# A change to a kernel

A Trainium2 kernel in raw Bass. Each change is traced through the code before it is run; then its result is given, and at the end why.

## The inputs

From the reference program:

~~~python
D_MODEL = 1024
BATCH = 1
SEQ = 256
DEPTH = 1
N_META = 16
BLOCK_Q = 128
EPS = 1e-6
MLA_HEADS = 8
MLA_Q_RANK = 256
MLA_KV_RANK = 256
MLA_NOPE_DIM = 64
MLA_ROPE_DIM = 32
MLA_V_DIM = 64
MLA_QK_DIM = MLA_NOPE_DIM + MLA_ROPE_DIM
ROPE_THETA = 10000.0
DIFF_HEADS = 4
DIFF_HEAD_DIM = 64
DIFF_V_DIM = 2 * DIFF_HEAD_DIM
DIFF_QK_WIDTH = DIFF_HEADS * 2 * DIFF_HEAD_DIM
DIFF_V_WIDTH = DIFF_HEADS * DIFF_V_DIM
NUM_BUCKETS = 32
MAX_DISTANCE = 128
_S1 = MLA_Q_RANK
_S2 = _S1 + MLA_KV_RANK
_S3 = _S2 + MLA_ROPE_DIM
_S4 = _S3 + DIFF_QK_WIDTH
_S5 = _S4 + DIFF_QK_WIDTH
IN_WIDTH = _S5 + DIFF_V_WIDTH
IN_SPLITS = (_S1, _S2, _S3, _S4, _S5)
MIX_WIDTH = MLA_HEADS * MLA_V_DIM + DIFF_V_WIDTH
PEER_HEADS = 8
PEER_N_KEYS = 128
PEER_N_EXPERTS = PEER_N_KEYS * PEER_N_KEYS
PEER_TOPK = 16
PEER_QUERY_DIM = 256
PEER_SUBKEY_DIM = PEER_QUERY_DIM // 2
PEER_CHUNK = 128
MEM_LEN = 256
HEAD_DIM = 64
CONV_CH = D_MODEL // 4
MOBA_WIDTH = D_MODEL // 2
GLA_WIDTH = D_MODEL // 4
def setup_inputs(seed=0):
    out = dict(first_inputs(seed))
    for name, value in second_inputs(seed + 1).items():
        if name != "x":
            out[name + "_2"] = value
    return out
def setup_inputs(seed=0):
    import zlib
    import numpy as np
    out = dict(_drawn_inputs(seed))
    spreads = {}
    factors = {'mla_q_norm': 5.27,
     'mla_kv_norm': 4.521,
     'mla_qk_norm_q': 5.222,
     'mla_qk_norm_k': 5.171,
     'sc_conv_b_2': 6.914,
     'gla_b_gate_2': 8.0,
     'gla_norm_g_2': 4.787,
     'norm_xattn_g_2': 8.0,
     'norm_mem_g_2': 8.0,
     'ffn_conv_b_2': 27.752,
     'norm_ffn_g_2': 8.0}
    for name, (base, spread) in spreads.items():
        noise = np.random.default_rng([zlib.crc32(name.encode()), seed]).standard_normal(out[name].shape)
        drawn = base * np.exp(spread * noise) if base else spread * noise
        out[name] = __import__('jax').numpy.asarray(drawn.astype(out[name].dtype))
    for name, factor in factors.items():
        out[name] = (out[name] * factor).astype(out[name].dtype)
    return out
~~~

## The kernel

This version passes the check below. Parts that the changes do not touch are left out, as marked.

~~~python
from contextlib import ExitStack
import math
import numpy as np
import concourse.bass as bass
from concourse import mybir
F32 = mybir.dt.float32
F32R = mybir.dt.float32r
BF16 = mybir.dt.bfloat16
U32 = mybir.dt.uint32
ALU = mybir.AluOpType
ACT = mybir.ActivationFunctionType
AX = mybir.AxisListType
P = 128
D = 1024
KT = D // P
NQ = 256
N_META = 16
# ... lines 18 to 20 left out
RING = 4
LOADS_AHEAD = RING + 2
QK, NOPE, ROPE, HEADS = 96, 64, 32, 8
# ... lines 24 to 27 left out
LINE = FAR + NQ + 1
PH, NKEYS, TOPK = 8, 128, 16
EARLY = 100
SOFT_AT = 5
EARLY_G = NQ // 4
MH, GH, GDK, GDV, CHUNK = 8, 4, 32, 64, 64
# ... lines 34 to 36 left out
FT = -(-FF // P)
B_IN = 0
B_MEM = B_IN + 17
B_OUT = B_MEM + 4
B_QUERY = B_OUT + KT
B_EARLY = B_QUERY + 4 * PH
B_BESIDE = B_QUERY + 2 * PH + EARLY - EARLY_G
B_V = B_QUERY + 2 * PH + EARLY
# ... lines 45 to 73 left out
class At:
    def __init__(self, first, i=0, stride=0):
        self.first, self.i, self.stride = first, i, stride
    def plus(self, k):
        return At(self.first + k, self.i, self.stride)
    def mod(self, m):
        assert self.stride % m == 0
        return self.first % m
    def div(self, m):
        assert self.stride % m == 0
        return self.value(self.first // m, self.stride // m)
    def value(self, first=None, stride=None):
        first = self.first if first is None else first
        stride = self.stride if stride is None else stride
        return first + self.i * stride if stride else first
def build(nc, dram):
    ctx = ExitStack()
    with ctx:
        def sb(name, shape, dt=F32):
            return ctx.enter_context(nc.sbuf_tensor(name, shape, dt))
        sems = {}
        def sem(name):
            if name not in sems:
                sems[name] = ctx.enter_context(nc.semaphore(name))
            return sems[name]
# ... lines 99 to 102 left out
        res = sb("res", [P, KT, NQ])
# ... lines 104 to 106 left out
        eps = sb("eps", [P, 8])
        kv_mem = sb("kv_mem", [P, RING, NQ])
        a_out = kv_mem
        route_t = sb("route_t", [P, 3, NQ])
        marks = route_t[:, :, :].rearrange("p a b -> p (a b)").bitcast(BF16).rearrange("p (m a b) -> p m a b", m=3, a=4)
        work = sb("work", [P, 2, 2, 4, P])
        h_op = sb("h_op", [P, 2, 2, NQ], F32R)
        big = sb("big", [P, NKEYS * NQ])
        ps = ctx.enter_context(nc.psum_tensor("ps", [P, 8, 512], F32))
        cursor = [0]
        def area(*shape, rows=P):
            size = int(np.prod(shape))
            a = big[0:rows, cursor[0]:cursor[0] + size]
            cursor[0] += size
            assert cursor[0] <= NKEYS * NQ, cursor[0]
            names = "abcd"[:len(shape)]
            if len(shape) > 1:
                a = a.rearrange(f"p ({' '.join(names)}) -> p {' '.join(names)}", **dict(zip(names, shape)))
            return a
# ... lines 126 to 128 left out
        rb = area(NK)
# ... lines 130 to 182 left out
        sub_keys = area(2 * PH, NKEYS)
        q_peer = area(2 * PH, NQ)
        top_v = area(2, 2 * PH, TOPK)
        top_i = area(2, 2 * PH, TOPK)
        top_f = area(2, 2 * PH, TOPK)
# ... lines 188 to 190 left out
        best = area(2, PH, TOPK)
        flat = area(2, PH, TOPK)
        ab_u = area(2, 2, PH, TOPK)
        ab_f = area(2, 2, PH, TOPK)
        expert = area(2, 2, PH, TOPK)
        soft = area(2, PH, TOPK)
# ... lines 197 to 202 stand in the diff
        proj2 = area(25, NQ)
        conv_u = area(2, NQ)
        conv_y = area(2, NQ)
        v_moba = area(2, 512)
# ... lines 207 to 237 left out
        ge = work[:, 0].rearrange("p a b c -> p a (b c)")[:, :, 0:NQ]
# ... lines 239 to 243 left out
        def pcol(name, k=0, rows=P):
            return par[0:rows, PARAMS[name][0] + k:PARAMS[name][0] + k + 1]
# ... lines 246 to 252 left out
        def x_k(part, k, T):
            return x_op[:, part, k * T:(k + 1) * T]
# ... lines 255 to 265 left out
        M_IN = 0
        M_OUT = M_IN + 17
        M_QUERY = M_OUT + KT
        M_PEER = M_QUERY + 2 * PH + EARLY
# ... lines 270 to 273 left out
        M_FFN = M_XO + 2
        R_ATTN, R_MEM, R_PEER, R_MIX, R_XATTN, R_FFN, R_FINAL = range(7)
        DEFERRED = (R_MIX, R_XATTN, R_FFN)
        def normed(r):
            return KT * sum(i not in DEFERRED for i in range(r))
# ... lines 279 to 284 stand in the diff
        for h in range(DH):
            units.append(dict(kind="diff", head=h, map=0, keys=NK, out=None))
            units.append(dict(kind="diff", head=h, map=1, keys=NK, out=HEADS + h))
        for h in range(MH):
            units.append(dict(kind="moba", head=h, keys=NQ, out=HEADS + DH + h))
# ... lines 290 to 325 left out
        def rest_taken(n):
            owner = lo_owner(n.first)
            before = sum(lo_owner(k) == owner for k in range(n.first))
            per = sum(lo_owner(n.first + k) == owner for k in range(n.stride))
# ... lines 330 to 332 left out
        def _(sp):
            sp.dma_start(par[:, :], dram["params"]).then_inc(sem("par_loaded"), 16)
            sp.wait_ge(sem("h_loaded2"), 16)
            def load(n):
                sp.dma_start(raw[:, n.mod(RING), :], dram["blocks"][bass.ds(n.value(), 1)].rearrange("a p c -> p (a c)")
                             ).then_inc(sem(f"raw_loaded{n.mod(RING)}"), 16)
            def next_load(n):
                if B_MEM <= n.first - RING < B_OUT:
                    sp.wait_ge(sem("block_used"), n.first - RING + 1)
                else:
                    sp.wait_ge(*rest_taken(n.plus(-RING)))
                load(n)
# ... lines 345 to 351 stand in the diff
                load(At(j))
            sp.dma_start(flat2(mem_t[:, :, :]), dram["mem_t"]).then_inc(sem("mem_loaded"), 16)
            for n in range(RING, B_EARLY + LOADS_AHEAD):
                next_load(At(n))
                w = n - LOADS_AHEAD - B_QUERY
                if w >= 0 and early(w) is not None:
                    store(At(early(w)), At(M_QUERY + w + 1))
            for k in range(B_BESIDE - B_EARLY):
                next_load(At(B_EARLY + LOADS_AHEAD + k))
                store(At(2 * PH + k), At(M_QUERY + 4 * PH + k + 1))
            with sp.Fori(0, EARLY_G // RING - 2) as i:
# ... lines 363 to 365 left out
            for j in range(RING):
                next_load(At(B_V - 2 * RING + LOADS_AHEAD + j))
                store(At(EARLY - 2 * RING + j), At(M_PEER - 2 * RING + j + 1))
            for n in range(B_V - RING + LOADS_AHEAD, B_V + RING + 2):
                next_load(At(n))
            def early_back(v):
                c = v.plus(-RING)
                sp.dma_start(a_in[:, v.mod(RING), :], early_store[bass.ds(c.value(), 1)].rearrange("a p t -> p (a t)")
                             ).then_inc(sem(f"early_loaded{v.mod(RING)}"), 16)
            for j in range(RING):
                sp.wait_ge(sem(f"early_stored{j}"), 16 * (EARLY // RING - 1))
            sp.wait_ge(sem("g_ready"), NQ // 4)
# ... lines 378 to 383 left out
            with sp.Fori(0, EARLY // RING - 2) as i:
                for j in range(RING):
                    next_load(At(B_V + RING + LOADS_AHEAD + j, i, RING))
                    sp.wait_ge(sem("act_used"), At(RING + j + 1, i, RING).value())
# ... lines 388 to 398 left out
        def _(pool):
# ... lines 400 to 404 left out
            def los(a, b):
                for n in range(a, b):
                    if lo_owner(n) == "pool":
                        lo(At(n))
# ... lines 409 to 423 left out
            pool_at, squares_added = [0], [0]
# ... lines 425 to 446 left out
            los(B_IN, B_IN + 1)
            norm_lo(R_ATTN, NK)
            los(B_IN + 1, B_IN + 9)
# ... lines 450 to 455 left out
            los(B_IN + 9, B_MEM)
            pool.wait_ge(sem("bias_loaded"), 16 * 2 * DH)
            pool.tensor_tensor(
                bias, bias, con("mask", at=cst).rearrange("p (t k) -> p t k", t=2).unsqueeze(1).to_broadcast([P, DH, 2, NK]),
                ALU.add).then_inc(sem("bias_ready"), 1)
            pool.wait_ge(sem("q_sum"), 1)
            pool.wait_ge(sem("k_sum"), 2)
            pool.memset(scores_sb[:, :, 0, P + N_META:2 * P], 0.0)
            normalise(U_MLA, U_MOBA)
            pool_at[0] = B_OUT
            add_squares(R_PEER, B_OUT)
            los(pool_at[0], B_QUERY + 2)
            norm_lo(R_PEER, NQ)
            los(B_QUERY + 2, B_QUERY + RING)
            with pool.Fori(1, (B_V - B_QUERY) // RING) as i:
                for j in range(RING):
                    lo(At(B_QUERY + j, i, RING))
            los(B_V, B_V + 2)
            def even(first, end):
                first += first % 2
                rounds = (end - first) // RING
                with pool.Fori(0, rounds) as i:
                    for j in range(0, RING, 2):
                        lo(At(first + j, i, RING))
                los(first + RING * rounds, end)
            even(B_V + 2, B_IN2 + 2)
            even(B_IN2 + 2, B_OUT2 + 2)
            normalise(U_MOBA, U_X)
            pool_at[0] = B_OUT2 + 2
            add_squares(R_XATTN, B_OUT2)
            los(pool_at[0], B_XO)
            pool.wait_ge(sem("x_odd"), KT // 2 * operands(R_XATTN))
            los(B_XO, B_FFN)
            normalise(U_X, U_END)
            los(B_FFN, B_FFN + 2)
            even(B_FFN + 2, N_BLOCKS)
        @block.scalar
        def _(act):
            def hi(n):
                s = n.mod(RING)
                act.wait_ge(sem(f"raw_loaded{s}"), n.div(RING) * 16 + 16)
                if n.first >= RING:
                    act.wait_ge(sem("block_used"), n.plus(1 - RING).value())
                act.activation(w_hi[:, s, :], raw[:, s, :], ACT.Copy).then_inc(sem("hi_done"), 1)
            ahead = [0]
            def his(upto):
                while ahead[0] < min(upto, N_BLOCKS):
                    if lo_owner(ahead[0]):
                        hi(At(ahead[0]))
                    ahead[0] += 1
            def evacuate(n, m, dst, rows=P, T=NQ, scale=1.0):
                act.wait_ge(sem("block_used"), n + 1)
                act.activation(dst, ps[0:rows, m % 2, 0:T], ACT.Copy, scale=scale).then_inc(sem("bank_free"), 1)
            def squares(src, k, T, n=1):
                act.activation(sq[:, k * T:(k + n) * T], src, ACT.Square).then_inc(sem("rms_squares"), n)
            def sqrt_table():
                act.activation(eps[:, 5:6], eps[:, 4:5], ACT.Sqrt)
            def root(r, T, bank=2):
                act.wait_ge(sem("rms_sum"), r + 1)
                act.activation(rt[:, 0:T], ps[:, bank, 0:T], ACT.Sqrt, scale=1.0 / D, bias=E_MODEL).then_inc(sem("rms_root"), 1)
            def norm_hi(r, T, n):
                if n:
                    act.wait_ge(sem("block_used"), n)
                for k in range(KT):
                    act.wait_ge(sem("rms_xf"), normed(r) + k + 1)
                    act.activation(x_k(0, k, T), xf[:, k * T:(k + 1) * T], ACT.Copy).then_inc(sem("rms_hi"), 1)
            def gained_hi(r, gain, tiles):
                for k in tiles:
                    act.activation(x_k(0, k, NQ), res[:, k, :], ACT.Copy, scale=pcol(gain, k)).then_inc(sem("rms_hi"), 1)
# ... lines 525 to 541 left out
            def line_out(h):
# ... lines 543 to 546 left out
                act.activation(line[:, LINE // 2:LINE], ps[:, 5, 0:LINE - LINE // 2], ACT.Copy).then_inc(sem("line_ready"), 1)
                act.wait_ge(sem("line_ready"), h + 1)
                act.dma_start(scratch[h, 0:P], line).then_inc(sem("line_stored"), 16)
            def evacuate_in(j):
                his(B_IN + j + 3)
                act.wait_ge(sem("block_used"), B_IN + j + 1)
# ... lines 553 to 564 left out
                ins.then_inc(sem("bank_free"), 1)
            def lat_squares(w):
                src, n = ((proj[:, 0:2, N_META:NK], NQ), (proj[:, 2:4, :], NK))[w]
                act.wait_ge(sem("bank_free"), M_IN + 2 * w + 2)
# ... lines 569 to 575 left out
            def v_out(t):
                rows = min(P, NK - P * t)
                act.wait_ge(sem("v_product"), t + 1)
                act.activation(v_mla[0:rows, t, :], ps[0:rows, 2 + t % 2, :], ACT.Copy).then_inc(sem("v_ready"), 1)
            def k_out(w):
# ... lines 581 to 583 left out
                act.activation(k_mla[0:NOPE, 4 * w:4 * w + 4, :], ps[0:NOPE, 4:8, 0:NK], ACT.Copy,
                               scale=pcol("qkk")[0:NOPE]).then_inc(sem("k_raw"), 1)
# ... lines 586 to 595 left out
            act.activation(mem_rt, ps[:, 3, 0:NQ], ACT.Sqrt, scale=1.0 / D, bias=E_MODEL).then_inc(sem("rms_root"), 1)
# ... lines 597 to 606 left out
            act.activation(flat2(q_mla), banks(4, 4)[0:QK, :], ACT.Copy, scale=pcol("qkq", rows=QK)).then_inc(sem("q_raw"), 1)
# ... lines 608 to 610 left out
            for h in range(DH):
                for t in range(2):
                    start = FAR - N_META - P * t
                    src = skewed[h, start:start + P * (LINE - 1)].rearrange("(p j) -> p j", j=LINE - 1)[:, 0:NK]
                    act.dma_start(bias[:, h, t, :], src).then_inc(sem("bias_loaded"), 16)
# ... lines 616 to 626 left out
            act.activation(rk[0:8, 0, :], ps[0:8, 3, 0:NK], ACT.Sqrt, scale=1.0 / QK, bias=E_MODEL[0:8]).then_inc(sem("k_root"), 1)
# ... lines 628 to 635 left out
            act.activation(rk[0:8, 1, :], ps[0:8, 3, 0:NK], ACT.Sqrt, scale=1.0 / 64, bias=E_MODEL[0:8]).then_inc(sem("k_root"), 1)
# ... lines 637 to 641 left out
            def memory_out(j):
                if j < 4:
                    act.wait_ge(sem("block_used"), B_MEM + j + 1)
                    act.activation(k_mem[:, j, :] if j < 2 else v_mem_t[:, j - 2, :], memory_at(j), ACT.Copy
                                   ).then_inc(sem("memory_out"), 1)
                else:
                    act.wait_ge(sem("v_mem_turned"), 1)
                    act.activation(flat2(v_mem), ps[:, 6, :], ACT.Copy).then_inc(sem("v_mem_ready"), 1)
                    act.wait_ge(sem("v_mem_ready"), 1)
                    act.wait_ge(sem("memory_out"), 4)
                    act.dma_start(mem_store, flat2(kv_mem[:, :, :])).then_inc(sem("mem_stored"), 16)
            def soft(u):
                act.wait_ge(sem("max_ready"), u + 1)
                kind, h = units[u]["kind"], units[u]["head"]
                for t in range(2):
                    n = seen(u, t)
                    s = scores_sb[:, u % 3, t, 0:n]
                    src = ps[:, 2 + 2 * (u % 2) + t, 0:n] if kind == "xattn" else s
# ... lines 660 to 662 left out
            def probs_out(u):
# ... lines 664 to 666 left out
                act.activation(probs_t[:, o % 2, 0:n], ps[:, 6, 0:n], ACT.Copy).then_inc(sem("probs_ready"), 1)
            def head_out(u):
                kind, h, o = units[u]["kind"], units[u]["head"], units[u]["out"]
                act.wait_ge(sem("out_done"), o + 1)
                if kind == "diff":
                    act.activation(sq[:, h * NQ:(h + 1) * NQ], ps[:, out_bank(o), 0:NQ], ACT.Square).then_inc(sem("sub_squares"), 1)
                    dst, src = o_diff[:, h, :], ps[:, out_bank(o), 0:NQ]
                else:
                    rows = slice(64 * (h % 2), 64 * (h % 2) + 64)
                    dst, src = x_k(0, out_tile(kind, h), NQ)[rows], ps[rows, out_bank(o), 0:NQ]
                act.activation(dst, src, ACT.Copy).then_inc(sem("y_hi"), 1)
            def mix_hi():
                act.wait_ge(sem("block_used"), B_OUT2)
                act.wait_ge(sem("mix_ready"), 2)
                act.activation(x_op[:, 0, 0:2 * NQ], flat2(conv_y), ACT.Copy).then_inc(sem("mix_hi"), 1)
                act.activation(x_op[:, 0, 6 * NQ:8 * NQ], flat2(y_gla), ACT.Copy).then_inc(sem("mix_hi"), 1)
            def attention(a, b, begun=0):
                for s, p, o in walk(a, b):
# ... lines 685 to 692 left out
                    if s in MEMORY_AT:
                        memory_out(MEMORY_AT.index(s))
                    if s in OUT_HI_AT:
                        his(B_OUT + OUT_HI_AT[s])
                    if s == U_MOBA + 3:
                        mix_hi()
                    if s in CROSS_HI_AT:
                        his(B_XO + CROSS_HI_AT[s])
            attention(U_MLA, U_MOBA)
            act.wait_ge(sem("sub_sum"), 1)
            act.activation(sub_r, ps[0:8, 0, 0:NQ], ACT.Sqrt, scale=1.0 / (P * (1 - LAMBDA_INIT) ** 2),
                           bias=E_SUB[0:8]).then_inc(sem("sub_root"), 1)
            memory_out(3)
            for h in range(DH):
                act.wait_ge(sem("sub_ready"), h + 1)
                act.activation(x_k(0, 4 + h, NQ), xf[:, h * NQ:(h + 1) * NQ], ACT.Copy).then_inc(sem("sub_hi"), 1)
            his(B_OUT + 4)
            for j in range(KT):
# ... lines 711 to 727 stand in the diff
                else:
                    early(At(w // 2), At(M_QUERY + w))
            for w in range(4 * PH, B_BESIDE - B_QUERY):
                his(B_QUERY + w + 3)
                early(At(w - 2 * PH), At(M_QUERY + w))
                if w == 4 * PH + SOFT_AT:
                    act.wait_ge(sem("soft_in"), 1)
                    act.activation(soft_flat, soft_flat, ACT.Exp).then_inc(sem("soft_exp"), 1)
            def beside(i):
                for j in range(RING):
                    act.wait_ge(sem("g_product"), At(j + 1, i, RING).value())
                    act.activation(G[:, :, bass.ds(At(4 * j, i, 4 * RING).value(), 4)],
                                   ps[:, 2 + j % 2, :].rearrange("p (t e) -> p e t", t=4), ACT.Copy
# ... lines 741 to 743 left out
            his(B_BESIDE + 3)
            beside(0)
            with act.Fori(1, EARLY_G // RING) as i:
                beside(i)
            with act.Fori(0, EARLY // RING) as i:
# ... lines 749 to 751 left out
            def chunk(d):
                act.wait_ge(sem("block_used"), d.value(B_PEER + max(2 * d.first, 1), 2 * d.stride))
                act.wait_ge(sem("act_used"), d.plus(EARLY - 1).value())
                act.activation(ge[:, d.mod(2), :], ps[:, d.mod(2), 0:NQ], ACT.Gelu).then_inc(sem("gelu_done"), 1)
# ... lines 756 to 768 left out
            act.wait_ge(sem("block_used"), B_IN2 - 3)
            for half in range(2):
                act.activation(sums[:, 0, 512 * half:512 * (half + 1)], ps[:, 4 + half, :], ACT.Copy).then_inc(sem("sums_out"), 1)
# ... lines 772 to 782 left out
            act.wait_ge(sem("block_used"), B_IN2 - 2)
# ... lines 784 to 790 left out
            act.activation(z, ps[:, 2, 0:NQ], ACT.Identity, bias=pcol("gate_b")).then_inc(sem("gate_z"), 1)
# ... lines 792 to 794 left out
            act.activation(z2, z2, ACT.Exp, scale=-1.0).then_inc(sem("gate_step"), 1)
# ... lines 796 to 801 left out
            act.activation(e_neg, csum, ACT.Exp, scale=-1.0).then_inc(sem("gla_exp"), 1)
            for n in range(NCH):
                last = csum[:, CHUNK * n + CHUNK - 1:CHUNK * n + CHUNK]
                act.activation(e_end[:, CHUNK * n:CHUNK * n + CHUNK], csum[:, CHUNK * n:CHUNK * n + CHUNK], ACT.Exp,
                               scale=-1.0, bias=last)
# ... lines 807 to 809 left out
            act.wait_ge(sem("bank_free"), M_IN2 + 7)
            act.activation(flat2(silu_o), flat2(proj2[:, 22:24, :]), ACT.Silu).then_inc(sem("silu_ready"), 1)
            act.wait_ge(sem("gla_turned"), 1)
            act.activation(flat2(v_gla), banks(2, 2)[0:CHUNK, :], ACT.Copy).then_inc(sem("gla_v"), 1)
            act.activation(flat2(kend_t), ps[0:CHUNK, 4, :], ACT.Copy).then_inc(sem("gla_v"), 1)
# ... lines 815 to 818 left out
            act.activation(o_gla, ps[:, 2:4, 0:NQ], ACT.Copy).then_inc(sem("gla_o"), 1)
            his(B_IN2 + 13)
            act.wait_ge(sem("gla_sum"), 1)
            act.activation(acc_sb[:, 0:512], ps[:, 4, :], ACT.Sqrt, scale=1.0 / GDV, bias=E_MODEL).then_inc(sem("gla_root"), 1)
# ... lines 823 to 832 left out
                act.wait_ge(sem("bank_free"), M_OUT2 + j + 1)
                squares(res[:, j, :], j, NQ)
            act.wait_ge(sem("block_used"), B_XQ)
# ... lines 836 to 843 left out
                act.wait_ge(sem("bank_free"), M_XO + b + 1)
# ... lines 845 to 850 left out
            def taps(p):
                for half, buf in enumerate((conv_a, conv_g)):
                    act.wait_ge(sem("bank_free"), p.value(M_FFN + 2 * p.first + half + 1, 2 * p.stride))
# ... lines 854 to 857 left out
            def silu(p):
                act.wait_ge(sem("conv_done"), p.value(2 * p.first + 1, 2 * p.stride))
                act.activation(act_a[:, p.mod(2), :], conv_a[:, p.mod(2), :], ACT.Silu).then_inc(sem("silu_done"), 1)
# ... lines 861 to 883 left out
        def _(dve):
# ... lines 885 to 889 left out
            def lo(n):
                dve.wait_ge(sem("hi_done"), n.value(taken(n.first)))
                s = n.mod(RING)
                dve.tensor_tensor(w_lo[:, s, :], raw[:, s, :], w_hi[:, s, :].bitcast(F32), ALU.subtract
                                  ).then_inc(sem("lo_dve"), 1)
            ahead = [0]
            def los(upto):
                while ahead[0] < min(upto, N_BLOCKS):
# ... lines 898 to 904 stand in the diff
                    dve.wait_ge(sem("rms_hi"), KT * (operands(r) - 1) + k + 1)
# ... lines 906 to 911 stand in the diff
                        lower(k - 1)
            def gained_lo(r, gain, tiles=range(KT)):
                for k in tiles:
                    dve.wait_ge(sem("rms_hi"), KT * (operands(r) - 1) + k + 1)
                    dve.scalar_tensor_tensor(out=x_k(1, k, NQ), in0=res[:, k, :], scalar=pcol(gain, k), in1=x_k(0, k, NQ).bitcast(F32),
                                             op0=ALU.mult, op1=ALU.subtract).then_inc(sem("x_odd" if k % 2 else "x_even"), 1)
            def inverse_root(r):
                dve.wait_ge(sem("rms_root"), r + 1)
                step(dve.reciprocal(rb[:, 0:NQ], rt[:, 0:NQ]))
# ... lines 921 to 923 left out
            norm(R_ATTN, h_t, "attn", NK)
# ... lines 925 to 946 left out
            def latent_norm(w):
                src, dst, n, gain = ((proj[:, 0:2, N_META:NK], cqn, NQ, "qn"), (proj[:, 2:4, :], ckvn, NK, "kvn"))[w]
# ... lines 949 to 959 left out
            dve.wait_ge(sem("bank_free"), M_IN + 5)
# ... lines 961 to 1004 left out
            def soft_in(u):
# ... lines 1006 to 1008 left out
                src = [ps[:, b + t, 0:seen(u, t)] for t in range(2)]
# ... lines 1010 to 1061 left out
            def finish(u):
# ... lines 1063 to 1068 left out
                dve.tensor_tensor(x_k(1, k, NQ)[rows], ps[rows, out_bank(o), 0:NQ], x_k(0, k, NQ)[rows].bitcast(F32),
                                  ALU.subtract).then_inc(sem("y_ready"), 1)
            def mix_lower():
                for w, (src, a) in enumerate(((conv_y, 0), (y_gla, 6))):
                    dve.wait_ge(sem("mix_hi"), w + 1)
                    dve.tensor_tensor(x_op[:, 1, a * NQ:(a + 2) * NQ], flat2(src), x_op[:, 0, a * NQ:(a + 2) * NQ].bitcast(F32),
                                      ALU.subtract).then_inc(sem("mix_lo"), 1)
            def attention(a, b, begun=0, inverted=0):
                before = None
                for s, p, o in walk(a, b):
# ... lines 1079 to 1093 left out
                    if s == U_X + 2:
                        los(B_XO + 2)
# ... lines 1096 to 1104 left out
            def sub_lower(h):
                dve.wait_ge(sem("sub_hi"), h + 1)
                dve.tensor_tensor(x_k(1, 4 + h, NQ), xf[:, h * NQ:(h + 1) * NQ], x_k(0, 4 + h, NQ).bitcast(F32), ALU.subtract
                                  ).then_inc(sem("y_ready"), 1)
            dve.wait_ge(sem("y_hi"), HEADS + DH)
            for h in range(DH):
                dve.wait_ge(sem("sub_spread"), h + 1)
                dve.scalar_tensor_tensor(out=xf[:, h * NQ:(h + 1) * NQ], in0=o_diff[:, h, :], scalar=pcol("subln"),
                                         in1=ps[:, 2 + h, 0:NQ], op0=ALU.mult, op1=ALU.mult).then_inc(sem("sub_ready"), 1)
# ... lines 1114 to 1127 stand in the diff
                    for t in range(2):
                        ins = dve.max(vals(t)[:, at], src(t) if half == 0 else rest_(t))
                    step(ins)
                    for t in range(2):
                        ins = dve.max_index(idx(t)[:, at].bitcast(U32), vals(t)[:, at], src(t) if half == 0 else rest_(t))
                    if half == 0:
                        for t in range(2):
                            ins = dve.match_replace(rest_(t), vals(t)[:, at], src(t), -3.0e38)
                        step(ins)
                return ins
            for j in range(2 * PH):
# ... lines 1139 to 1204 left out
            def split(c, a, chunk):
# ... lines 1206 to 1209 left out
                if c.first >= 2:
                    n = B_V + c.first - 1 if c.first < EARLY + 2 else B_PEER + 2 * (c.first - EARLY) - 1
                    dve.wait_ge(sem("block_used"), c.value(n, c.stride if c.first < EARLY else 2 * c.stride))
# ... lines 1213 to 1216 left out
            def early(c):
                if c.first < RING:
                    split(c, a_out[:, c.mod(RING), :], c.plus(EARLY - RING))
                else:
                    dve.wait_ge(sem(f"early_loaded{c.mod(RING)}"), c.div(RING) * 16)
# ... lines 1222 to 1230 left out
                dve.wait_ge(sem("bank_free"), M_PEER - RING + 1 + c)
# ... lines 1232 to 1247 left out
            dve.wait_ge(sem("block_used"), B_IN2 - 3)
# ... lines 1249 to 1251 left out
            def add_sum(r):
                for b in range(4):
                    if b < 3:
                        dve.wait_ge(sem("sum_ready"), 3 * r + b + 1)
                    else:
                        dve.wait_ge(sem("block_used"), (B_IN2, N_BLOCKS)[r])
# ... lines 1258 to 1265 left out
            def evacuate_in2(j):
                while at_in2[0] <= j:
# ... lines 1268 to 1270 left out
                    dve.wait_ge(sem("block_used"), B_IN2 + k + 1)
                    dve.scalar_tensor_tensor(out=proj2[:, tile, :], in0=ps[:, (M_IN2 + k) % 2, 0:NQ],
                                             scalar=0.125 if 6 <= tile < 10 else 1.0, in1=rb[:, 0:NQ], op0=ALU.mult, op1=ALU.mult
                                             ).then_inc(sem("bank_free"), 1)
# ... lines 1275 to 1287 left out
            dve.wait_ge(sem("bank_free"), M_IN2 + 3)
# ... lines 1289 to 1324 left out
            dve.wait_ge(sem("bank_free"), M_IN2 + 17)
# ... lines 1326 to 1346 left out
            dve.wait_ge(sem("bank_free"), M_XQ)
# ... lines 1348 to 1350 left out
            for j in range(2):
                dve.wait_ge(sem("block_used"), B_XQ + j + 1)
                dve.scalar_tensor_tensor(out=q_x[:, j, :], in0=ps[:, (M_XQ + j) % 2, 0:NQ], scalar=0.125, in1=rb[:, 0:NQ],
                                         op0=ALU.mult, op1=ALU.mult).then_inc(sem("bank_free"), 1)
# ... lines 1355 to 1357 left out
            for b in range(2):
                dve.wait_ge(sem("block_used"), B_XO + b + 1)
                four = flat2(res[:, 4 * b:4 * b + 4, :])
                dve.tensor_tensor(four, banks(2 + 2 * b, 2), four, ALU.add).then_inc(sem("bank_free"), 1)
                los(B_FFN + 1)
                dve.wait_ge(sem("bank_free"), M_XO + b + 1)
# ... lines 1364 to 1366 left out
            def scale(p, half):
                done = B_FFN + 1 + half if p.first == 0 else B_FFN + 3 * p.first + half
                dve.wait_ge(sem("block_used"), p.value(done, 3 * p.stride))
                dve.tensor_tensor(up_out[:, half, p.mod(2), :], ps[:, half, 0:NQ], rb[:, 0:NQ], ALU.mult
                                  ).then_inc(sem("bank_free"), 1)
            def conv(p):
                for half, buf in enumerate((conv_a, conv_g)):
                    dve.wait_ge(sem("tap_done"), p.value(2 * p.first + half + 1, 2 * p.stride))
                    for back, done in ((1, "conv_step"), (2, "conv_done")):
# ... lines 1376 to 1380 left out
                        if back == 1:
                            dve.wait_ge(sem("conv_step"), p.value(2 * p.first + half + 1, 2 * p.stride))
            def gate(p):
                b = p.mod(2)
                dve.wait_ge(sem("conv_done"), p.value(2 * p.first + 2, 2 * p.stride))
# ... lines 1386 to 1388 left out
                if p.first >= 2:
                    dve.wait_ge(sem("block_used"), p.value(B_FFN + 3 * (p.first - 2) + 5, 3 * p.stride))
# ... lines 1391 to 1394 left out
            def tile(p):
# ... lines 1396 to 1399 left out
                scale(p, 1)
                conv(p)
                if n.plus(1).mod(2):
                    lo(n.plus(1))
                gate(p)
                if n.plus(2).mod(2):
                    lo(n.plus(2))
            los(B_FFN + 3)
            tile(At(0))
            with dve.Fori(0, (FT - 2) // 4) as i:
                for j in range(4):
                    tile(At(1 + j, i, 4))
            for half in range(2):
                scale(At(FT - 1), half)
# ... lines 1414 to 1416 left out
            norm(R_FINAL, res, "final", NQ, operand=False)
        @block.tensor
        def _(pe):
            def parts(s, wa, wb, k_hi, k_lo):
# ... lines 1421 to 1427 stand in the diff
                        pe.wait_ge(*free)
# ... lines 1429 to 1436 stand in the diff
                return (sem("bank_free"), m - 1) if m >= 2 else None
            def projections(n, m, count, T=NQ, ready=None):
                for j in range(count):
                    project(At(n + j), (m + j) % 2, T, bank_free(m + j), ready if j == 0 else None)
            def norm_sum(r, k, T, bank=2):
                pe.wait_ge(sem("rms_squares"), KT * r + k + 1)
                mm = pe.matmul(ps[:, bank, 0:T], ones[:, :], sq[:, k * T:(k + 1) * T], start=(k == 0), stop=(k == KT - 1))
                if k == KT - 1:
                    mm.then_inc(sem("rms_sum"), 1)
            def norm(r, T, bank=2):
                for k in range(KT):
                    norm_sum(r, k, T, bank)
            def operand(r):
# ... lines 1450 to 1455 stand in the diff
                pe.matmul(ps[:, 2, 0:NQ], ones[:, :], sq[:, (KT - 1) * NQ:KT * NQ], start=False, stop=True
                          ).then_inc(sem("rms_sum"), 1)
            def spread(b, stationary, src, n, rows=P):
                for a in range(0, n, 512):
                    e = min(n, a + 512)
                    mm = pe.matmul(ps[0:rows, b + a // 512, 0:e - a], stationary, src[:, a:e], start=True, stop=True)
                return mm
            def keep_warm(n, bank):
                for _ in range(n):
                    pe.matmul(ps[:, bank, 0:P], ones[:, :], ones[:, :], start=True, stop=True)
            pe.wait_ge(sem("ones_set"), 1)
            norm(R_ATTN, NK)
            keep_warm(20, 5)
            def project_in(j, tiles=range(KT)):
                n, m = B_IN + j, M_IN + j
                project(At(n), m % 2, NK, bank_free(m), operand(R_ATTN) if j == 0 else None, tiles)
# ... lines 1472 to 1568 left out
            pe.wait_ge(sem("bank_free"), M_IN + 13)
# ... lines 1570 to 1588 left out
            def memory(j, tiles=range(KT)):
                if j < 4:
                    n = B_MEM + j
                    if tiles[0] == 0:
                        pe.wait_ge(sem(f"raw_loaded{n % RING}"), 16 * (n // RING) + 16)
                        pe.wait_ge(sem("rms_xf"), KT * (R_MEM + 1))
                        if j:
                            pe.wait_ge(sem("memory_out"), j)
# ... lines 1597 to 1599 left out
                    if tiles[-1] == KT - 1:
                        mm.then_inc(sem("block_used"), 1)
                else:
                    pe.wait_ge(sem("memory_out"), 4)
# ... lines 1604 to 1696 left out
            pe.wait_ge(sem("bank_free"), M_OUT)
            pe.wait_ge(sem("k_ready"), 3)
            for t in range(3):
                rows = min(P, NK - P * t)
                if t == 2:
                    keep_warm(5, 0)
# ... lines 1703 to 1706 left out
            keep_warm(4, 0)
# ... lines 1708 to 1710 left out
            keep_warm(8, 6)
# ... lines 1712 to 1714 left out
            def heads_out(k):
                return (sem("y_ready"), 2 * k + 2 if k < HEADS // 2 else HEADS // 2 + k + 1)
            pe.wait_ge(sem("y_ready"), HEADS)
            pe.wait_ge(sem("memory_out"), 4)
# ... lines 1719 to 1727 stand in the diff
                if j >= 2:
                    pe.wait_ge(sem("key_scores_read"), j - 1)
                for t in range(2):
                    mm = pe.matmul(ps[:, 2 + j % 2, NKEYS * t:NKEYS * (t + 1)], q_peer[:, j, P * t:P * t + P], sub_keys[:, j, :],
                                   start=True, stop=True)
# ... lines 1733 to 1739 stand in the diff
            pe.wait_ge(sem("route_ready"), 1)
            for w, j in enumerate((0, 1, 0)):
                for t in range(2):
                    pe.transpose(routed[:, w, P * t:P * t + P], expert[:, j, t].rearrange("p a b -> p (a b)"), ident)
# ... lines 1744 to 1747 left out
            projections(B_EARLY + last, M_QUERY + 4 * PH + last, 1)
            def beside(i, first=False):
                for j in range(RING):
# ... lines 1751 to 1759 left out
                    project(At(B_BESIDE + j, i, RING), m.mod(2), NQ, (sem("bank_free"), m.plus(-1).value()))
# ... lines 1761 to 1763 left out
            def expand(n, b, first, last):
# ... lines 1765 to 1772 left out
                mm.then_inc(sem("block_used"), 1)
            def expand_tokens(n, b, first=False):
# ... lines 1775 to 1781 left out
                mm.then_inc(sem("block_used"), 1)
# ... lines 1783 to 1793 left out
            def chunk(d, turn=False):
                n = At(B_PEER + 1 + 2 * d.first, d.i, 2 * d.stride)
                project(n, (d.first + 1) % 2, NQ, (sem("gelu_done"), d.value()) if d.first else None)
# ... lines 1797 to 1810 left out
            pe.wait_ge(sem("bank_free"), M_PEER)
# ... lines 1812 to 1827 left out
            pe.wait_ge(sem("bank_free"), M_IN2 + 1)
# ... lines 1829 to 1832 left out
            pe.wait_ge(sem("bank_free"), M_IN2 + 5)
# ... lines 1834 to 1876 left out
            pe.wait_ge(sem("bank_free"), M_IN2 + 11)
# ... lines 1878 to 1884 left out
            pe.wait_ge(sem("bank_free"), M_IN2 + 19)
# ... lines 1886 to 1889 left out
            pe.wait_ge(sem("bank_free"), M_OUT2)
            pe.wait_ge(sem("mv_ready"), 2)
            def first_out2(part):
                pe.wait_ge(sem("mix_lo"), part + 1)
# ... lines 1894 to 1901 left out
            pe.wait_ge(sem("bank_free"), M_XQ + 1)
# ... lines 1903 to 1906 left out
            pe.wait_ge(sem("bank_free"), M_XO)
            def cross_out(b, k, tiles=range(4)):
# ... lines 1909 to 1916 left out
                if k == 1:
                    mm.then_inc(sem("block_used"), 1)
# ... lines 1919 to 1926 left out
            def up(p, n):
                for half in range(2):
                    free = (sem("bank_free"), p.value(M_FFN + 2 * p.first - 1 + half, 2 * p.stride)) if p.first else None
# ... lines 1930 to 1987 left out
def layout(a):
    def lay(name):
        return np.asarray(a[name], np.float32)
    def tiles(w):
# ... lines 1992 to 2010 left out
    ffn = [up_a[0], up_g[0]] + [w for t in range(FT - 1) for w in (up_a[t + 1], up_g[t + 1], down[t])] + [down[-1]]
# ... lines 2012 to 2070 left out
~~~

## The check

Each version is built for the chip and then run in the instruction-level simulator with its race detector on. The run must end, and the outputs must be finite and agree with the reference within bounds. A version can fail by a data race, a semaphore race, a deadlock, NaN or inf, wrong values, a read of memory that it has not written, or a refusal by the build. The simulator fills memory that was never written with NaN and refuses most reads of bytes that still belong to an earlier tile. The race detector takes semaphore waits and drains, with what follows from them, as order. Queue order serves between TensorE's matmuls and transposes, except in the row-tile case below; on another engine it does not order a compute instruction's write after an earlier compute instruction's read, whatever the distance. It also counts as data races, when nothing orders them, two engines on one PSUM bank and 32-partition quadrant, reads included; two matmuls from different row tiles of one tiling mode into one bank and quadrant; and two Pool instructions in which different Q7 cores both read or both write the same 16 partitions, the cores being counted from each operand's start partition. A wait on an engine's compute instruction covers its earlier compute instructions. Most reads of SBUF or PSUM bytes last written under another tensor's name are refused, padding included.

## Change 1, to the kernel above

~~~diff
--- before.py
+++ after.py
@@ -197,6 +197,7 @@
         soft_parts = area(3, 2, PH * TOPK)
         soft_cut = area(2, PH * TOPK)
         soft_s = area(2, PH)
+        first_op = area(2, KT, NQ).bitcast(F32R)
         cursor[0] = common
         cst2 = area(N_CONSTS - N_CONSTS_KEPT)
         w_gate = area(P, rows=16)
@@ -279,6 +280,7 @@
         def operands(r):
             return r + 1 if r < R_MEM else r
         q_sums = 512 - 32
+        UNDIVIDED = 4
         units = []
         for h in range(HEADS):
             units.append(dict(kind="mla", head=h, keys=NK, out=h))
@@ -345,7 +347,10 @@
             def early(w):
                 return (w // 2 if w % 2 else None) if w < 4 * PH else w - 2 * PH
             def store(c, m):
-                sp.wait_ge(sem("bank_free"), m.value())
+                if c.first < UNDIVIDED // 2 and not c.stride:
+                    sp.wait_ge(sem("undivided_gelu"), c.first + 1)
+                else:
+                    sp.wait_ge(sem("bank_free"), m.value())
                 sp.dma_start(early_store[bass.ds(c.value(), 1)].rearrange("a p t -> p (a t)"), a_out[:, c.mod(RING), :]
                              ).then_inc(sem(f"early_stored{c.mod(RING)}"), 16)
             for j in range(RING):
@@ -711,17 +716,23 @@
                 his(B_OUT + j + 4)
                 act.wait_ge(sem("bank_free"), M_OUT + j + 1)
                 squares(res[:, j, :], j, NQ)
+                act.activation(first_op[:, 0, j, :], res[:, j, :], ACT.Copy, scale=pcol("ffn", j)).then_inc(sem("first_hi"), 1)
             act.dma_start(flat2(sub_keys), dram["sub_keys"]).then_inc(sem("sub_keys_loaded"), 16)
             root(R_PEER, NQ)
+            memory_out(4)
+            his(B_QUERY + UNDIVIDED)
             norm_hi(R_PEER, NQ, B_QUERY)
-            memory_out(4)
             act.wait_ge(sem("mem_stored"), 16)
+            for c in range(UNDIVIDED // 2):
+                act.wait_ge(sem("undivided_out"), c + 1)
+                act.activation(a_out[:, c, :], ge[:, c, :], ACT.Gelu).then_inc(sem("undivided_gelu"), 1)
             def early(c, m):
                 act.wait_ge(sem("block_used"), m.plus(B_QUERY - M_QUERY + 1).value())
                 if c.first >= RING:
                     act.wait_ge(sem(f"early_stored{c.mod(RING)}"), c.div(RING) * 16)
                 act.activation(a_out[:, c.mod(RING), :], ps[:, m.mod(2), 0:NQ], ACT.Gelu).then_inc(sem("bank_free"), 1)
-            for w in range(4 * PH):
+            act.wait_ge(sem("bank_free"), M_QUERY + UNDIVIDED)
+            for w in range(UNDIVIDED, 4 * PH):
                 his(B_QUERY + w + 3)
                 if w % 2 == 0:
                     evacuate(B_QUERY + w, M_QUERY + w, q_peer[:, w // 2, :])
@@ -898,7 +909,7 @@
                     if lo_owner(ahead[0]) == "dve":
                         lo(At(ahead[0]))
                     ahead[0] += 1
-            def norm(r, src, gain, T, operand=True):
+            def norm(r, src, gain, T, operand=True, between={}):
                 dve.wait_ge(sem("rms_root"), r + 1)
                 step(dve.reciprocal(rb[:, 0:T], rt[:, 0:T]))
                 def lower(k):
@@ -906,6 +917,8 @@
                     dve.tensor_tensor(x_k(1, k, T), xf[:, k * T:(k + 1) * T], x_k(0, k, T).bitcast(F32), ALU.subtract
                                       ).then_inc(sem("x_even"), 1)
                 for k in range(KT):
+                    for w in between.get(k, ()):
+                        undivided(w)
                     dve.scalar_tensor_tensor(out=xf[:, k * T:(k + 1) * T], in0=src[:, k, :], scalar=pcol(gain, k),
                                              in1=rb[:, 0:T], op0=ALU.mult, op1=ALU.mult).then_inc(sem("rms_xf"), 1)
                     if operand and k % 2:
@@ -1114,14 +1127,29 @@
                 if h:
                     sub_lower(h - 1)
             sub_lower(DH - 1)
+            def first_lower(k):
+                dve.wait_ge(sem("first_hi"), k + 1)
+                dve.scalar_tensor_tensor(out=first_op[:, 1, k, :], in0=res[:, k, :], scalar=pcol("ffn", k),
+                                         in1=first_op[:, 0, k, :].bitcast(F32), op0=ALU.mult, op1=ALU.subtract
+                                         ).then_inc(sem("first_lo"), 1)
             def add_residual(n, m, dst, src):
                 dve.wait_ge(sem("block_used"), n + 1)
                 dve.tensor_tensor(dst, ps[:, m % 2, 0:NQ], src, ALU.add).then_inc(sem("bank_free"), 1)
             for k in range(KT):
                 los(min(B_OUT + k + 3, B_QUERY))
+                if k:
+                    first_lower(k - 1)
                 add_residual(B_OUT + k, M_OUT + k, res[:, k, :], h_t[:, k, N_META:NK])
+            first_lower(KT - 1)
+            def undivided(w):
+                dst = q_peer[:, w // 2, :] if w % 2 == 0 else ge[:, w // 2, :]
+                dve.wait_ge(sem("block_used"), B_QUERY + w + 1)
+                ins = dve.tensor_tensor(dst, ps[:, (M_QUERY + w) % 2, 0:NQ], rb[:, 0:NQ], ALU.mult).then_inc(sem("bank_free"), 1)
+                if w % 2:
+                    ins.then_inc(sem("undivided_out"), 1)
             dve.wait_ge(sem("bank_free"), M_QUERY)
-            norm(R_PEER, res, "ffn", NQ)
+            norm(R_PEER, res, "ffn", NQ, between={0: (0, 1), 4: (2,)})
+            undivided(3)
             def top16(src, rest_, vals, idx):
                 for half in range(2):
                     at = slice(8 * half, 8 * half + 8)
@@ -1421,7 +1449,7 @@
                 return ((w_hi[:, s, wa:wb], k_hi), (w_hi[:, s, wa:wb], k_lo), (w_lo[:, s, wa:wb], k_hi))
             def arrived(n):
                 pe.wait_ge(*rest_taken(n))
-            def project(n, m_bank, T=NQ, free=None, ready=None, tiles=range(KT), last=KT - 1):
+            def project(n, m_bank, T=NQ, free=None, ready=None, tiles=range(KT), last=KT - 1, x=x_k):
                 if 0 in tiles:
                     arrived(n)
                     if free is not None:
@@ -1429,8 +1457,8 @@
                 for k in tiles:
                     if ready is not None and ready(k) is not None:
                         pe.wait_ge(*ready(k))
-                    for j, (w, x) in enumerate(parts(n.mod(RING), k * P, k * P + P, x_k(0, k, T), x_k(1, k, T))):
-                        mm = pe.matmul(ps[:, m_bank, 0:T], w, x, start=(k == 0 and j == 0), stop=(k == last and j == 2))
+                    for j, (w, xp) in enumerate(parts(n.mod(RING), k * P, k * P + P, x(0, k, T), x(1, k, T))):
+                        mm = pe.matmul(ps[:, m_bank, 0:T], w, xp, start=(k == 0 and j == 0), stop=(k == last and j == 2))
                 if last in tiles:
                     mm.then_inc(sem("block_used"), 1)
             def bank_free(m):
@@ -1450,6 +1478,8 @@
                 return lambda k: (sem("x_odd" if k % 2 else "x_even"), KT // 2 * (operands(r) - 1) + k // 2 + 1)
             def mixed(n, m, r, begun):
                 projections(n + begun, m + begun, KT - begun)
+                mixed_sum(r)
+            def mixed_sum(r):
                 pe.wait_ge(sem("squares_added"), KT - 2 if r == R_PEER else 2 * (KT - 2))
                 pe.matmul(ps[:, 2, 0:NQ], ones[:, :], sq[:, 0:NQ], start=True, stop=False)
                 pe.wait_ge(sem("rms_squares"), KT * (r + 1))
@@ -1719,9 +1749,15 @@
             for half in (range(KT // 2), range(KT // 2, KT)):
                 for j in range(2):
                     project(At(B_OUT + j), (M_OUT + j) % 2, NQ, (sem("bank_free"), M_OUT), heads_out if j == 0 else None, half)
-            mixed(B_OUT, M_OUT, R_PEER, 2)
+            def undivided(w, tiles=range(KT)):
+                project(At(B_QUERY + w), (M_QUERY + w) % 2, NQ, bank_free(M_QUERY + w),
+                        (lambda k: (sem("first_lo"), k + 1)) if w == 0 else None, tiles, x=lambda part, k, T: first_op[:, part, k, :])
+            projections(B_OUT + 2, M_OUT + 2, KT - 2)
+            undivided(0)
+            mixed_sum(R_PEER)
             memory(4)
-            keep_warm(14, 5)
+            undivided(1)
+            undivided(2)
             def key_scores(j):
                 pe.wait_ge(sem("sub_keys_loaded"), 16)
                 pe.wait_ge(sem("bank_free"), M_QUERY + 2 * j + 1)
@@ -1733,7 +1769,10 @@
                 mm.then_inc(sem("key_scores"), 1)
             for j in range(2 * PH):
                 for w in range(2 * j, 2 * j + 2):
-                    projections(B_QUERY + w, M_QUERY + w, 1, NQ, operand(R_PEER) if w == 0 else None)
+                    if w >= UNDIVIDED:
+                        projections(B_QUERY + w, M_QUERY + w, 1, NQ, operand(R_PEER) if w == UNDIVIDED else None)
+                    elif w == UNDIVIDED - 1:
+                        undivided(w)
                 key_scores(j)
             last = B_BESIDE - B_EARLY - 1
             projections(B_EARLY, M_QUERY + 4 * PH, last)
~~~

### Trace

1. The hunks, in order.
- `first_op = area(2, KT, NQ).bitcast(F32R)`: 4096 words per partition in `big`.
- `UNDIVIDED = 4`.
- SP `store`: c = 0 and 1 wait on `undivided_gelu` instead of `bank_free`.
- ACT: writes `first_op[:, 0]` and increments `first_hi`. `memory_out(4)` moves before `norm_hi`, `his(B_QUERY + UNDIVIDED)` is added, two Gelus read `ge`, and the evacuation loop starts at w = 4.
- DVE `norm`: gains `between`.
- DVE: `first_lower` writes `first_op[:, 1]`. `undivided(w)` scales banks 0 and 1 by `rb` into `q_peer` or `ge`. The call is `between={0: (0, 1), 4: (2,)}`, then `undivided(3)`.
- PE: `project` gains `x=`, and `mixed_sum` is split out.
- PE: `undivided(0)` comes before the sum and `undivided(1)`, `undivided(2)` after `memory(4)`. `keep_warm(14, 5)` goes, and w = 3 runs in the key-score loop.
- No Pool line changes.

2. Constants: B_MEM = 17, B_OUT = 21, B_QUERY = 29, M_OUT = 17, M_QUERY = 25.

3. `first_op`: do the bytes overlap something live? Its start depends on left-out area lines, as do the total and the place of `h_t`, which `add_residual` still reads. The printed lines do not decide this. On the value side, ACT writes part 0 after `bank_free` ≥ M_OUT+j+1, so `res[:, j]` is complete. DVE writes part 1 after `first_hi` ≥ k+1. PE waits `first_lo` ≥ k+1, which covers part 0 through the DVE wait. Every tile k = 0, 4, 7 has a writer before its first read. The operand is F32R as in `x_op`, and the DVE write has two SBUF tensor inputs, both from partition 0.

4. Arithmetic: is the late division sound? The old operand was res·gain·rb, with `rb` varying only by token column. The new product is (W · res·gain), multiplied by `rb` per column on evacuation. That is the same value. `rb` is written by the `step(dve.reciprocal(...))` before `between[0]` is served.

5. Banks. w = 0: m = 25, bank 1, `bank_free` ≥ 24, so m = 23 is evacuated. w = 1: m = 26, bank 0, ≥ 25. w = 2: m = 27, bank 1, ≥ 26, which needs DVE `undivided(0)`. w = 3: m = 28, ≥ 27. The DVE increments run 26, 27, 28, 29. ACT waits `bank_free` ≥ 29 before w = 4, so the count stays ordered across the handover. Bank 2, read by ACT's `root`, is overwritten by `key_scores(0)` only after `bank_free` ≥ 26, which follows `rms_root`. That closes the bank questions.

6. Does moving `undivided(0)` before `mixed_sum` block PE? It needs block 29 split. ACT runs `his(B_OUT + j + 4)`, at j = 7 up to 32, so hi of 29, 30 and 31 is done. By the end of `los(pool_at[0], B_QUERY + 2)` Pool has lowered 29 and 30, before its `norm_lo`. So w = 0 and w = 1 can run. `mixed_sum` waits for squares that ACT and Pool produce without the new products. `memory(4)` needs `memory_out` ≥ 4, already produced by `memory_out(3)`.

7. Does w = 2 find its weights? Block 31 sits in slot 3. `project` begins with `arrived(n)`, which is `pe.wait_ge(*rest_taken(n))`, the owner's low part. Who lowers block 31, and when? Pool's printed order is:
`los(pool_at[0], B_QUERY + 2)`
`norm_lo(R_PEER, NQ)`
`los(B_QUERY + 2, B_QUERY + RING)`
The first covers up to block 30 and the last covers 31 and 32. Pool's following loop lowers all four residues unfiltered. DVE's `los(min(B_OUT + k + 3, B_QUERY))` stops at 29, so even with DVE as owner block 31 would not be lowered before `norm`.

8. What does Pool's `norm_lo(R_PEER, NQ)` need? Its body is left out. DVE `norm` lowers only k-1 for odd k, with `x_even`; PE still waits `x_odd` for odd tiles of this operand. The odd tiles 1, 3, 5, 7 are therefore Pool's work. The low part of tile 5 or 7 subtracts ACT's hi part, which ACT's `norm_hi` makes only after `rms_xf` ≥ normed(r)+k+1, that is, after DVE has written xf tile 5 or 7.

9. DVE in `norm`: at k = 0 it serves w = 0 and 1, and at k = 4 it calls `undivided(2)` before writing xf tile 4. That call waits `block_used` ≥ B_QUERY+3 = 32. Only PE's w = 2 product gives the 32nd count, because products increment in order. So:
- DVE at k = 4 waits for PE w = 2;
- PE w = 2 waits in `arrived(At(31))` for the low part of block 31;
- Pool reaches block 31 only after `norm_lo` has lowered tiles 5 and 7;
- ACT gives hi of tiles 4 to 7 only after DVE's `rms_xf` for them;
- DVE writes those only after `undivided(2)`.
The circle is closed. The Trainium skill (TensorE) states that matmuls run in program order and describes ScalarE, VectorE and GpSimdE queues as strict FIFO, so nothing steps around its blocked neighbour.

10. Could an earlier increment satisfy `rest_taken(31)`? Its count is by owner, and the blocks before 31 are exactly those already counted. Taking a lower value would let SP overwrite `raw` slots too early in the passing kernel. In the other direction, could `his(B_QUERY + UNDIVIDED)` help? It handles hi of block 32 after `block_used` ≥ 29 and is not on the low path. SP's `raw` load of block 31 waits only on block 27, so loading is not the obstacle.

11. The remaining places. ACT's Gelu for c = 1 waits `undivided_out` ≥ 2, which is `undivided(3)`. It stands after `norm_hi`, and SP's `store` for c = 0, 1 follows `undivided_gelu`. `a_out` is overwritten after `mem_stored`. These close, but are reached only past the circle.

12. Ranking: the overlap of `first_op` with hidden areas is unknown and rests on unseen lines. The circle of step 9 does not depend on timing: all five links hold on every schedule. The forecast is that the run stops with DVE at k = 4 of the R_PEER norm, PE at w = 2, Pool inside `norm_lo` and ACT inside `norm_hi`.

Verdict before the run: it deadlocks (chance of passing: 4 in 100).

### Result

The version was refused by the build.

~~~text
AssertionError: I-2752: 2 semaphore updates (bank_free, undivided_out) on one instruction; bass accepts 1. The compiler would reject undivided_out. Put undivided_out on a later instruction.
  line 894, in build: @block.vector
  line 1151, in _: norm(R_PEER, res, "ffn", NQ, between={0: (0, 1), 4: (2,)})
  line 921, in norm: undivided(w)
  line 1149, in undivided: ins.then_inc(sem("undivided_out"), 1)
~~~

## Trying a fix

The message refuses I-2752 for two updates, `bank_free` and `undivided_out`. `undivided(w)` puts `bank_free` on its multiply and, for odd w, `undivided_out` on that same `ins`; `between` reaches w = 1 first, and w = 3 would repeat it. The change added both. The second is needless: M_QUERY = 25, so completion of w = 2c + 1 raises `bank_free` to M_QUERY + 2c + 2, 27 or 29. ACT can wait for those. All counted increments come from DVE, and ACT increments only after 29. No other printed instruction carries two. The refusal also hid step 9's circle: `undivided(2)` needs block 31, which Pool lowers after `norm_lo`. Pool must lower it first; its inputs, hi of block 31 and `block_used` 28, precede the norm.

~~~diff
--- before.py
+++ after.py
@@ -470,7 +470,7 @@
             pool_at[0] = B_OUT
             add_squares(R_PEER, B_OUT)
-            los(pool_at[0], B_QUERY + 2)
+            los(pool_at[0], B_QUERY + 3)
             norm_lo(R_PEER, NQ)
-            los(B_QUERY + 2, B_QUERY + RING)
+            los(B_QUERY + 3, B_QUERY + RING)
             with pool.Fori(1, (B_V - B_QUERY) // RING) as i:
                 for j in range(RING):
@@ -725,5 +725,5 @@
             act.wait_ge(sem("mem_stored"), 16)
             for c in range(UNDIVIDED // 2):
-                act.wait_ge(sem("undivided_out"), c + 1)
+                act.wait_ge(sem("bank_free"), M_QUERY + 2 * c + 2)
                 act.activation(a_out[:, c, :], ge[:, c, :], ACT.Gelu).then_inc(sem("undivided_gelu"), 1)
             def early(c, m):
@@ -1145,7 +1145,5 @@
                 dst = q_peer[:, w // 2, :] if w % 2 == 0 else ge[:, w // 2, :]
                 dve.wait_ge(sem("block_used"), B_QUERY + w + 1)
-                ins = dve.tensor_tensor(dst, ps[:, (M_QUERY + w) % 2, 0:NQ], rb[:, 0:NQ], ALU.mult).then_inc(sem("bank_free"), 1)
-                if w % 2:
-                    ins.then_inc(sem("undivided_out"), 1)
+                dve.tensor_tensor(dst, ps[:, (M_QUERY + w) % 2, 0:NQ], rb[:, 0:NQ], ALU.mult).then_inc(sem("bank_free"), 1)
             dve.wait_ge(sem("bank_free"), M_QUERY)
             norm(R_PEER, res, "ffn", NQ, between={0: (0, 1), 4: (2,)})
~~~

Each multiply now has one update, and the counts 27 and 29 still cover both writes of `ge`. Pool's order of blocks stays 30, 31, 32, so its low counts keep their meaning, while block 31 no longer waits for the norm. Block 32 is asked for only after DVE has written all of xf. The risks left are hidden overlaps: `first_op` with `h_t` in `big`, and `ge` in `work` with scratch of the top-16 search. Chance of passing: 62 in 100.

The patched version was refused by the build.

~~~text
DOES NOT COMPILE: [INTERNAL_ERROR] [NCC_INLA001] Unhandled exception with message: === BIR verification failed ===
Reason: Instruction output is consumed by FP32r matmult I-5393 but is not rounded to FP32r
Instruction: I-610
Opcode: TensorTensor
Instruction Source: (TensorTensor: I-610)Source Kernel "kernel:"File "kernel.py",line 458
Output index: 0
Argument AP:
Access Pattern: [[32768,96],[272,8],[1,256]]
Offset: 4896
Memory Location: {big}@SB<0,97952>(128x131072)#Internal DebugInfo: <big||[128, 32768]>
[cut]
~~~

### A second try, on top of the first

The double update is gone; the first patch left a fault that it had hidden. The message names FP32r matmult I-5393 and, as the unrounded producer in `{big}`, TensorTensor I-610; its end is cut. `big` is F32 storage, written by many plain F32 instructions. Of the change, `first_op = area(2, KT, NQ).bitcast(F32R)` is the line that makes an FP32r operand there, so I-5393 is likely one of its products. A separate tensor beside `big` does not fit: it needs 4096 words, 16384 bytes, while `big` ends at 97952 + 131072 = 229024 of 229376 bytes. The operand can instead be read as F32, as `key_scores` reads `q_peer` and `sub_keys`. Both matmul operands then take F32: `first_op` loses its bitcast and the weights get one for these products.

~~~diff
--- before.py
+++ after.py
@@ -198,5 +198,5 @@
         soft_cut = area(2, PH * TOPK)
         soft_s = area(2, PH)
-        first_op = area(2, KT, NQ).bitcast(F32R)
+        first_op = area(2, KT, NQ)
         cursor[0] = common
         cst2 = area(N_CONSTS - N_CONSTS_KEPT)
@@ -1131,5 +1131,5 @@
                 dve.wait_ge(sem("first_hi"), k + 1)
                 dve.scalar_tensor_tensor(out=first_op[:, 1, k, :], in0=res[:, k, :], scalar=pcol("ffn", k),
-                                         in1=first_op[:, 0, k, :].bitcast(F32), op0=ALU.mult, op1=ALU.subtract
+                                         in1=first_op[:, 0, k, :], op0=ALU.mult, op1=ALU.subtract
                                          ).then_inc(sem("first_lo"), 1)
             def add_residual(n, m, dst, src):
@@ -1457,5 +1457,5 @@
                         pe.wait_ge(*ready(k))
                     for j, (w, xp) in enumerate(parts(n.mod(RING), k * P, k * P + P, x(0, k, T), x(1, k, T))):
-                        mm = pe.matmul(ps[:, m_bank, 0:T], w, xp, start=(k == 0 and j == 0), stop=(k == last and j == 2))
+                        mm = pe.matmul(ps[:, m_bank, 0:T], w if x is x_k else w.bitcast(F32), xp, start=(k == 0 and j == 0), stop=(k == last and j == 2))
                 if last in tiles:
                     mm.then_inc(sem("block_used"), 1)
~~~

No product of `first_op` is FP32r any more, so the rounding rule has nothing to demand of writers in `big`. The values hold: part 0 carries the full res·gain, part 1 the small remainder, and the three products still sum to W times it. Waits and counts stay. What remains open is whether `first_op` or `ge` meets live bytes in left-out lines, which would show as a race or wrong values. Chance of passing: 64 in 100.

The patched version passed the check.

The run confirms that both refusals are gone; the patched version was not run on a chip. It cures them, giving up FP32r for the early products. The Pool hunk, untested alone, guesses at `norm_lo` and `lo`; calling `undivided(2)` after `norm` would also open that circle. "All counted increments come from DVE" is false: ACT's `evacuate_in` made earlier ones. "Block 32 is asked for only after" xf is false: PE asks after w = 2.

## Why change 1 failed

Two rules of the build decide. The message of the first refusal gives one: a compute instruction takes one semaphore update. Every printed instruction kept to it before the change. For w = 0 the multiply carries `bank_free` alone, so `undivided(0)` is legal, and `undivided(1)` is where the builder stops.

The second refusal gives the other: an output that an FP32r matmul consumes must be rounded to FP32r. Before the change, the printed FP32r operand `h_op` stood in a tensor declared F32R, while `key_scores` read its operands from `big` as F32. `first_op` was the printed exception, an FP32r view inside F32 storage. The named producer is none of its two writers, which both write through that view, so the refusal likely concerns the storage that they share with plain F32 writers. Reading `first_op` as F32 on both sides of the product removes the demand.

On a chip. The build refuses this version, so no program exists and nothing reaches a chip.

The trace in hindsight. Step 5's counts are right, and the repair relies on them, but the step did not examine how many updates one instruction carried. Step 11 likewise took "`undivided_out` ≥ 2, which is `undivided(3)`" as a closed count. The expression `.then_inc(sem("bank_free"), 1)` followed by `ins.then_inc(sem("undivided_out"), 1)` was printed. A test of each new instruction against the builder's limit would have stopped at the first odd w, before any question of run order.

Step 3 passed the second fault with "The operand is F32R as in `x_op`". It asked which lines write `first_op`, but not what else is written to `big` as plain F32.

Step 9's circle was never run: both refusals came before any schedule, and the patched version lowers block 31 ahead of `norm_lo`. It leans on step 8, whose `norm_lo` body is left out, so its Pool link is likely rather than shown. Step 12 forecast a stopped run, although a build refusal precedes every schedule.

To carry over. When a change adds a semaphore to an instruction that already increments one, count the `then_inc` calls on that single instruction first, including those attached later through a saved name such as `ins`; this builder accepts one. When it adds an FP32r operand, check also whether its storage is shared with plain F32 writers.
